# A change to a kernel

A Trainium2 kernel in Tile for eight cores. Each change is traced through the code before it is run; then its result is given, and at the end why.

## The inputs

From the reference program:

~~~python
D_MODEL = 2048
BATCH = 1
SEQ = 512
DEPTH = 2
GRID_W = 64
CTX_LEN = 256
HEAD_DIM = 128
Q_BLOCK = 128
ROPE_BASE = 10000.0
EPS = 1e-6
NEG_INF = -1e30
A_HEADS = 8
A_QK_DIM = 64
A_V_DIM = 128
B_HEADS = 8
B_KV_HEADS = 2
WINDOW = 128
NBAND = (WINDOW + Q_BLOCK - 1) // Q_BLOCK
PAD = NBAND * Q_BLOCK
BAND = (2 * NBAND + 1) * Q_BLOCK
C_HEADS = 8
C_KV_HEADS = 2
D_HEADS = 8
D_Q_RANK = 512
D_KV_RANK = 256
D_NOPE = 128
D_ROPE = 64
D_V = 128
A_Q = A_HEADS * 2 * A_QK_DIM
A_K = A_HEADS * 2 * A_QK_DIM
A_V = A_HEADS * A_V_DIM
A_IN = A_Q + A_K + A_V
B_Q = B_HEADS * HEAD_DIM
B_K = B_KV_HEADS * HEAD_DIM
B_V = B_KV_HEADS * HEAD_DIM
B_IN = B_Q + B_K + B_V
C_Q = C_HEADS * HEAD_DIM
C_K = C_KV_HEADS * HEAD_DIM
C_V = C_KV_HEADS * HEAD_DIM
C_IN = C_Q + C_K + C_V
D_IN = D_Q_RANK + D_KV_RANK + D_ROPE
MIX_WIDTH = A_HEADS * A_V_DIM + B_HEADS * HEAD_DIM
EVEN_IN = A_IN + B_IN + MIX_WIDTH
ODD_IN = C_IN + D_IN + MIX_WIDTH
N_EVEN = (DEPTH + 1) // 2
N_ODD = DEPTH // 2
def setup_float32(seed: int = 0) -> dict:
    key = jax.random.key(0)
    ks = jax.random.split(key, 23)
    n = lambda k, shape, s: jax.random.normal(k, shape, jnp.float32) * s
    gain = lambda k, shape: 1.0 + 0.02 * jax.random.normal(k, shape, jnp.float32)
    return {
        "x": n(ks[0], (BATCH, SEQ, D_MODEL), 1.0),
        "c": n(ks[1], (BATCH, D_MODEL), 1.0),
        "ctx": n(ks[2], (BATCH, CTX_LEN, D_MODEL), 1.0),
        "c_ctx": n(ks[3], (D_MODEL,), 1.0),
        "w_mod": n(ks[4], (DEPTH, D_MODEL, 3 * D_MODEL), 0.5 * D_MODEL ** -0.5),
        "b_mod": n(ks[5], (DEPTH, 3 * D_MODEL), 0.01),
        "norm_g": gain(ks[6], (DEPTH, D_MODEL)),
        "w_o": n(ks[7], (DEPTH, MIX_WIDTH, D_MODEL), MIX_WIDTH ** -0.5),
        "final_g": gain(ks[8], (D_MODEL,)),
        "e_w_in": n(ks[9], (N_EVEN, D_MODEL, EVEN_IN), D_MODEL ** -0.5),
        "a_lam_q1": n(ks[10], (N_EVEN, A_QK_DIM), 0.1),
        "a_lam_k1": n(ks[11], (N_EVEN, A_QK_DIM), 0.1),
        "a_lam_q2": n(ks[12], (N_EVEN, A_QK_DIM), 0.1),
        "a_lam_k2": n(ks[13], (N_EVEN, A_QK_DIM), 0.1),
        "a_sub_g": gain(ks[14], (N_EVEN, A_V_DIM)),
        "b_sink": n(ks[15], (N_EVEN, B_HEADS), 1.0),
        "o_w_in": n(ks[16], (N_ODD, D_MODEL, ODD_IN), D_MODEL ** -0.5),
        "c_q_g": gain(ks[17], (N_ODD, HEAD_DIM)),
        "c_k_g": gain(ks[18], (N_ODD, HEAD_DIM)),
        "d_q_a_g": gain(ks[19], (N_ODD, D_Q_RANK)),
        "d_kv_a_g": gain(ks[20], (N_ODD, D_KV_RANK)),
        "d_w_q_b": n(ks[21], (N_ODD, D_Q_RANK, D_HEADS * (D_NOPE + D_ROPE)), D_Q_RANK ** -0.5),
        "d_w_kv_b": n(ks[22], (N_ODD, D_KV_RANK, D_HEADS * (D_NOPE + D_V)), D_KV_RANK ** -0.5),
    }
def setup_float32(seed=0):
    import zlib
    import numpy as np
    out = dict(_drawn_inputs(seed))
    spreads = {}
    factors = {'b_mod': 8.0,
     'norm_g': 8.0,
     'final_g': 23.87,
     'a_lam_q1': 8.0,
     'a_lam_k1': 3.508,
     'a_lam_q2': 200.0,
     'a_lam_k2': 3.92,
     'a_sub_g': 8.0,
     'b_sink': 8.0,
     'c_q_g': 8.0,
     'c_k_g': 8.0,
     'd_q_a_g': 8.0,
     'd_kv_a_g': 8.0,
     'd_w_q_b': 5.155}
    for name, (base, spread) in spreads.items():
        noise = np.random.default_rng([zlib.crc32(name.encode()), seed]).standard_normal(out[name].shape)
        drawn = base * np.exp(spread * noise) if base else spread * noise
        out[name] = __import__('jax').numpy.asarray(drawn.astype(out[name].dtype))
    for name, factor in factors.items():
        out[name] = (out[name] * factor).astype(out[name].dtype)
    return out
def setup_inputs():
    return {k: jnp.asarray(v).astype(jnp.bfloat16) for k, v in setup_float32(0).items()}
~~~

## The kernel

This version passes the check below. Parts that the changes do not touch are left out, as marked.

~~~python
import math
import ml_dtypes
import numpy as np
import concourse.tile as tile
from concourse import bass, mybir
F32 = mybir.dt.float32
BF = mybir.dt.bfloat16
HF = mybir.dt.float16
ACT = mybir.ActivationFunctionType
ALU = mybir.AluOpType
AX = mybir.AxisListType
EPS = 1e-6
GROUPS = [list(range(8))]
MASKED = -1e30
def input_shard_spec():
    cores = ("core_a", "core_b", "hbm")
    return {
        "x": (None, None, cores),
        "ctx": (None, None, cores),
        "w_o": (None, None, cores),
        "norm_g": (None, cores),
        "final_g": (cores,),
    }
def _bc(a, d, n):
    shape = list(a.shape)
    shape[d] = n
    return a.broadcast_to(shape)
def _angles(dim):
    rows = 512 // 64
    row = np.repeat(np.arange(rows), 64).astype(np.float32)
    col = np.tile(np.arange(64), rows).astype(np.float32)
    n = dim // 4
    inv = (np.float32(10000.0) ** (-np.arange(n, dtype=np.float32) / np.float32(n))).astype(np.float32)
    ang = np.concatenate([row[:, None] * inv[None], col[:, None] * inv[None]], axis=-1)
    return np.cos(ang).astype(np.float32), np.sin(ang).astype(np.float32)
def _tables():
    c64, s64 = _angles(64)
    c128, s128 = _angles(128)
    full = np.concatenate([c64, s64, c128, s128], axis=1)
    own = np.zeros((8, 96, 192), np.float32)
    for r in range(8):
# ... lines 42 to 48 left out
    perm = np.zeros((128, 2, 128), np.float32)
    for i, h in enumerate((32, 64)):
        for m in range(128):
            if (m // h) % 2 == 0:
# ... lines 53 to 56 left out
def kernel(tc, ins, outs):
    nc = tc.nc
    out = outs[0]
    psp = nc.sync.partition_id()
    pdve = nc.vector.partition_id()
    tT, perm_np, own = _tables()
# ... lines 63 to 69 left out
    masks = np.stack([np.where(k >= q, 0.0, MASKED), np.where(k <= q, 0.0, MASKED)], 1).astype(np.float32)
    mask_d = nc.inline_tensor(masks.reshape(128, 256).astype(bf), "band")
    oc = np.zeros((98, 96), np.float32)
    oc[:96] = np.eye(96)
    oc[96, :64] = 1.0
    oc[97, 64:] = 1.0
    oc_d = nc.inline_tensor(oc, "own_const")
    from contextlib import ExitStack
    with ExitStack() as es:
        cp = es.enter_context(tc.sbuf_pool(name="const", bufs=1))
        wp = es.enter_context(tc.sbuf_pool(name="weights", bufs=1))
        ap = es.enter_context(tc.sbuf_pool(name="act", bufs=1))
        tp = es.enter_context(tc.sbuf_pool(name="tmp", bufs=2))
        sp = es.enter_context(tc.sbuf_pool(name="small", bufs=3))
        ppj = es.enter_context(tc.psum_pool(name="ppj", bufs=1))
        psc = es.enter_context(tc.psum_pool(name="psc", bufs=2))
        ptp = es.enter_context(tc.psum_pool(name="ptp", bufs=1))
        po = es.enter_context(tc.psum_pool(name="po", bufs=1))
        es.enter_context(tc.manual_schedule(engines={mybir.EngineType.PE, mybir.EngineType.SP}))
        def scores():
            return psc.tile([128, 1024], F32, name="sc")
        def pj():
            return ppj.tile([128, 1024], F32, name="pj")
        def tps(dt=HF):
            return ptp.tile([128, 1024], dt, name="tps")
        def ops():
            return po.tile([128, 512], F32, name="ops")
        def kslices(dst, src):
            nc.sync.dma_start(out=dst, in_=src.rearrange("(k p) n -> p k n", p=128))
        class Filler:
            def __init__(self, gens=()):
                self.gens = list(gens)
                self.post = []
            def add(self, *gens):
                self.gens.extend(gens)
            def later(self, n, fn):
                self.post.append([n, fn])
            def tick(self):
                for p in list(self.post):
                    p[0] -= 1
                    if p[0] <= 0:
                        self.post.remove(p)
                        p[1]()
            def run(self, n):
                for _ in range(n):
                    while self.gens:
                        try:
                            next(self.gens[0])
                            break
                        except StopIteration:
                            self.gens.pop(0)
                    self.tick()
            def drain(self):
                while self.gens or self.post:
                    self.run(1)
        cvec = cp.tile([128, 2, 16], BF, name="cvec")
        nc.scalar.dma_start(out=cvec[:, 0, :], in_=ins["c"][0].rearrange("(p k) -> p k", k=16))
        nc.scalar.dma_start(out=cvec[:, 1, :], in_=ins["c_ctx"][:].rearrange("(p k) -> p k", k=16))
        identb = cp.tile([128, 128], BF, name="identb")
        nc.scalar.dma_start(out=identb[:], in_=ident_d[:])
        vrow = ap.tile([100, 128], BF, name="kvs")
        nc.scalar.dma_start(out=vrow[0:96, :], in_=ins["b_mod"][:].rearrange("l (t p) -> (l t) p", p=128))
        nc.scalar.dma_start(out=vrow[96:100, :], in_=ins["norm_g"][:].rearrange("l (t p) -> (l t) p", p=128))
        def load_wm(name, parts):
            t = wp.tile([128, 16, len(parts), 256], BF, name=name)
            for i, (l, sec) in enumerate(parts):
                nc.sync.dma_start(
                    out=t[:, :, i, :],
                    in_=ins["w_mod"][l][:, bass.ds(psp * 256 + 2048 * sec, 256)].rearrange("(p k) n -> p k n", k=16))
            return t
        xnat = ap.tile([128, 6, 256], BF, name="xnat")
        nc.sync.dma_start(out=xnat[:, 0:4, :], in_=ins["x"][0].rearrange("(t p) n -> p t n", p=128))
        nc.sync.dma_start(out=xnat[:, 4:6, :], in_=ins["ctx"][0].rearrange("(t p) n -> p t n", p=128))
        wmA = [load_wm("t1", [(0, 0)]), load_wm("t6", [(0, 1)])]
        w0 = ins["e_w_in"][0]
        W0a = wp.tile([128, 16, 4, 128], BF, name="t4")
        def load_a(s):
            kslices(W0a[:, :, s, :], w0[:, bass.ds(psp * 128 + 1024 * s, 128)])
        load_a(2)
        load_a(0)
        ident = cp.tile([128, 128], HF, name="ident")
        nc.vector.tensor_copy(ident[:], identb[:])
        identf = cp.tile([128, 128], F32, name="identf")
        nc.vector.tensor_copy(identf[:], identb[:])
        onesb = cp.tile([128, 1], HF, name="onesb")
        nc.vector.memset(onesb[:], 1.0)
        onesf = cp.tile([128, 128], F32, name="onesf")
        nc.vector.memset(onesf[:], 1.0)
        mhalf = cp.tile([128, 8], F32, name="mhalf")
        nc.vector.memset(mhalf[:], -0.5)
        def rsqrt(dst, src):
            n = src.shape[1]
            nc.gpsimd.tensor_tensor(out=dst, in0=src, in1=mhalf[0:src.shape[0], 0:n], op=ALU.pow)
        def block(outs_, n, stream=None):
            return tc.collective(replica_groups=GROUPS, shared_outs=outs_, sems=n, stream=stream)
        def bcast(cc, i, dst, src, pat="R p f -> S p R f"):
            inc = cc.remote_dma_broadcast_einops(dst, src, remote_sem=cc.sems[i], repeat=pat)
            cc.wait_inc(cc.sems[i], inc, acquire=[dst])
        def allgather(dst, src, stream=None):
            with block([dst], 1, stream) as cc:
                bcast(cc, 0, dst, src)
        cth = cp.tile([128, 2, 16], F32, name="cth")
        nc.scalar.activation(cth[:], cvec[:], ACT.Tanh, scale=0.5)
        nc.vector.tensor_scalar(cth[:], cth[:], 0.5, 0.5, op0=ALU.mult, op1=ALU.add)
        nc.vector.tensor_tensor(out=cth[:], in0=cth[:], in1=cvec[:], op=ALU.mult)
        cs = cp.tile([128, 16, 2, 2], HF, name="cs")
        nc.vector.tensor_copy(cs[:, :, 0, :].rearrange("p k v -> p v k"), cth[:])
        nc.vector.tensor_tensor(out=cs[:, :, 1, :].rearrange("p k v -> p v k"), in0=cth[:],
                                in1=cs[:, :, 0, :].rearrange("p k v -> p v k"), op=ALU.subtract)
        vT = cp.tile([128, 100], F32, name="vT")
        bm = cp.tile([128, 6, 2], F32, name="bm")
        def load_vT():
            t_ = tps(BF)
            nc.tensor.transpose(t_[:, 0:100], vrow[:], identb[0:100, 0:100])
            nc.vector.tensor_copy(vT[:], t_[:, 0:100])
            nc.vector.tensor_copy(bm[:], vT[:, 0:96].rearrange("p (a j) -> p a j", j=16)[:, :, bass.ds(pdve * 2, 2)])
        modT = cp.tile([128, 12, 2], F32, name="modT")
        def mod_mm(ps, c0, wm, i, t):
            for k in range(16):
                nc.tensor.matmul(ps[:, c0:c0 + 4], lhsT=wm[:, k, i, 128 * t:128 * t + 128],
                                 rhs=cs[:, k].rearrange("p h v -> p (h v)"), start=(k == 0), stop=(k == 15))
        def mod_fin(ps, c0, j):
            m = sp.tile([128, 4], F32, name="mod_s")
            nc.vector.tensor_copy(m[:], ps[:, c0:c0 + 4])
            nc.vector.scalar_tensor_tensor(out=modT[:, j, :], in0=m[:, 0:2], scalar=bm[:, (j // 6) * 3 + j % 3, (j // 3) % 2:(j // 3) % 2 + 1], in1=m[:, 2:4],
                                           op0=ALU.add, op1=ALU.add)
        acol = cp.tile([128, 2, 2, 2], F32, name="acol")
        def mod_cols(l, t):
            nc.vector.tensor_scalar(acol[:, l, t, :], modT[:, l * 6 + t * 3 + 1, :], 1.0,
                                    vT[:, 96 + 2 * l + t:97 + 2 * l + t], op0=ALU.add, op1=ALU.mult)
        xT = ap.tile([128, 2, 768], F32, name="xT")
        sq = ap.tile([128, 2, 768], HF, name="sq")
# ... lines 202 to 207 left out
        def stats_send(cc, i, got, n):
            ps = scores()
            for d0 in range(0, n, 512):
                d1 = min(n, d0 + 512)
                for t in range(2):
                    nc.tensor.matmul(ps[0:1, d0:d1], lhsT=onesb[:], rhs=sq[:, t, d0:d1], start=(t == 0), stop=(t == 1))
            row = tp.tile([1, 768], F32, name="gth", bufs=1)
            nc.scalar.copy(row[:, 0:n], ps[0:1, 0:n])
            bcast(cc, i, got[:, 0:n], row[:, 0:n], "R v f -> S (R v) f")
        def stats_got():
            return tp.tile([8, 768], F32, name="rowg", bufs=1)
        def stats_rstd(got, n):
            ps = ops()
            for j in range(n // 128):
                nc.tensor.matmul(ps[:, j:j + 1], lhsT=got[:, 128 * j:128 * j + 128], rhs=onesf[0:8, 0:1],
                                 start=True, stop=True)
            m = sp.tile([128, 8], F32, name="rs_m")
            nc.vector.tensor_scalar(m[:, 0:n // 128], ps[:, 0:n // 128], 256.0 / 2048, EPS, op0=ALU.mult, op1=ALU.add)
            r = sp.tile([128, 8], F32, name="rs_r")
            rsqrt(r[:, 0:n // 128], m[:, 0:n // 128])
            return r
        rb = ap.tile([128, 768], F32, name="rb")
        oc = cp.tile([98, 96], F32, name="oc")
        lh2 = cp.tile([98, 96], F32, name="lh2")
        def rstd_bcast(got):
            r = stats_rstd(got, 768)
            dg = tp.tile([128, 6, 128], F32, name="u")
            nc.vector.tensor_tensor(out=dg[:], in0=_bc(identf[:].unsqueeze(1), 1, 6), in1=_bc(r[:, 0:6].unsqueeze(2), 2, 128),
                                    op=ALU.mult)
            ps = pj()
            for j in range(6):
                nc.tensor.matmul(ps[:, 128 * j:128 * j + 128], lhsT=onesf[:], rhs=dg[:, j, :], start=True, stop=True)
            nc.scalar.copy(rb[:], ps[:, 0:768])
            rbo = tp.tile([98, 96], F32, name="rbo", bufs=1)
            nc.gpsimd.memset(rbo[96:98, :], 1.0)
            nc.vector.tensor_copy(rbo[0:96, 0:64], rb[0:96, bass.ds(pdve * 64, 64)])
            nc.vector.tensor_copy(rbo[0:96, 64:96], rb[0:96, bass.ds(pdve * 32 + 512, 32)])
            nc.vector.tensor_tensor(out=lh2[:], in0=oc[:], in1=rbo[:], op=ALU.mult)
        def new_hs(name):
            return ap.tile([128, 2, 770], HF, name=name)
        def put_h(hs, l, t):
            nc.vector.tensor_scalar(hs[:, t, 0:512], xT[:, t, 0:512], acol[:, l, t, 0:1], None, op0=ALU.mult)
            nc.scalar.activation(hs[:, t, 512:768], xT[:, t, 512:768], ACT.Copy, scale=acol[:, l, t, 1:2])
            nc.gpsimd.tensor_copy(hs[:, t, 768:770], modT[:, l * 6 + t * 3, :])
        def put_lo(lo, hs, l, t):
            for v, (a, b) in enumerate([(0, 512), (512, 768)]):
                nc.vector.scalar_tensor_tensor(out=lo[:, t, a:b], in0=xT[:, t, a:b], scalar=acol[:, l, t, v:v + 1],
                                               in1=hs[:, t, a:b], op0=ALU.mult, op1=ALU.subtract)
            nc.gpsimd.tensor_tensor(out=lo[:, t, 768:770], in0=modT[:, l * 6 + t * 3, :], in1=hs[:, t, 768:770],
                                    op=ALU.subtract)
        psm = ops()
        hs = new_hs("hs")
        hl = new_hs("hown2")
        got0 = stats_got()
        hgs = [ap.tile([128, 8, 770], HF, name="big%d" % t) for t in range(2)]
        hlo = wp.tile([128, 2, 8, 770], HF, name="lo")
        with block([got0[:], hgs[0][:], hgs[1][:], hlo[:]], 5) as cc:
            stats_send(cc, 0, got0, 768)
            for sec in range(2):
                mod_mm(psm, 4 * sec, wmA[sec], 0, 0)
# ... lines 268 to 272 left out
                put_h(hs, 0, t)
                bcast(cc, 1 + t, hgs[t][:], hs[:, t, :])
                if t == 0:
                    for sec in range(2):
                        mod_mm(psm, 8 + 4 * sec, wmA[sec], 0, 1)
            for t in range(2):
                put_lo(hl, hs, 0, t)
                bcast(cc, 3 + t, hlo[:, t], hl[:, t, :])
        HI = [hgs[0][:], hgs[1][:]]
        LO = [hlo[:, 0], hlo[:, 1]]
        perm = cp.tile([128, 2, 128], F32, name="perm")
        nc.sync.dma_start(out=perm[:], in_=perm_d[:].rearrange("p (t n) -> p t n", t=2))
        townt = cp.tile([96, 192], F32, name="townt")
        nc.sync.dma_start(out=townt[:], in_=own_d[bass.ds(psp * 96, 96), :])
        nc.sync.dma_start(out=oc[:], in_=oc_d[:])
        tabT = cp.tile([128, 4, 512], F32, name="tabT")
        nc.sync.dma_start(out=tabT[0:1, 0, 0:8].bitcast(HF)[:, 0:8], in_=hgs[1][0:1, 0, 0:8])
        load_a(1)
        nc.sync.dma_start(out=tabT[:], in_=full_d[:].rearrange("p (t n) -> p t n", t=4))
        later = [(0, 2), (1, 2), (1, 0), (1, 1)]
        wml = [load_wm("t1", [later[0]])]
        W0g = wp.tile([128, 16, 2, 128], BF, name="t6")
        for s in range(2):
            kslices(W0g[:, :, s, :], w0[:, bass.ds(psp * 128 + 4608 + 1024 * s, 128)])
        wml.append(load_wm("t1", [later[1]]))
        load_a(3)
        W0v = wp.tile([128, 16, 256], BF, name="wo0")
        kslices(W0v[:], w0[:, 4352:4608])
        wml.append(load_wm("t1", [later[2]]))
        lamv = cp.tile([128, 4, 64], BF, name="lamv")
        for i, nm in enumerate(["a_lam_q1", "a_lam_k1", "a_lam_q2", "a_lam_k2"]):
            nc.sync.dma_start(out=lamv[:, i, :], in_=_bc(ins[nm][0:1, :], 0, 128))
        sinkb = cp.tile([128, 1], BF, name="sinkb")
        nc.sync.dma_start(out=sinkb[:], in_=_bc(ins["b_sink"][0:1, bass.ds(psp, 1)], 0, 128))
        subg = cp.tile([128, 1], BF, name="subg")
        nc.sync.dma_start(out=subg[:], in_=ins["a_sub_g"][0].rearrange("(p o) -> p o", o=1))
        mask = cp.tile([128, 256], BF, name="mask")
        nc.sync.dma_start(out=mask[:], in_=mask_d[:])
        wml.append(load_wm("t1", [later[3]]))
        W0k = wp.tile([128, 16, 256], BF, name="t1")
        kslices(W0k[:], w0[:, 4096:4352])
        rstd_bcast(got0)
        def rope(dst, src, cos, sin, g, h):
            p = src.shape[0]
            ta = tp.tile([128, 256], F32, name="ropea", bufs=1)
            tb = tp.tile([128, 256], F32, name="ropeb", bufs=1)
            va = ta[0:p, 0:g * 2 * h].rearrange("p (g t f) -> p g t f", g=g, t=2)
            vb = tb[0:p, 0:g * 2 * h].rearrange("p (g t f) -> p g t f", g=g, t=2)
            nc.vector.tensor_tensor(out=va, in0=src,
                                    in1=_bc(_bc(cos.unsqueeze(1).unsqueeze(1), 1, g), 2, 2), op=ALU.mult)
            sb = _bc(sin.unsqueeze(1), 1, g)
            nc.vector.scalar_tensor_tensor(out=vb[:, :, 0, :], in0=src[:, :, 1, :], scalar=-1.0, in1=sb,
                                           op0=ALU.mult, op1=ALU.mult)
            nc.vector.tensor_tensor(out=vb[:, :, 1, :], in0=src[:, :, 0, :], in1=sb, op=ALU.mult)
            nc.gpsimd.tensor_tensor(out=dst, in0=va, in1=vb, op=ALU.add)
        def rope_mm(src, kind, p=128):
            ps = ops()
            nc.tensor.matmul(ps[0:p, :], lhsT=perm[0:p, kind, 0:p], rhs=src, start=True, stop=True)
            return ps
        def ropeT(dst, src, ps, kind, p=128, scale=1.0):
            qc = tp.tile([128, 512], F32, name="rqc", bufs=1)
            qs = tp.tile([128, 512], F32, name="rqs", bufs=1)
            nc.vector.scalar_tensor_tensor(out=qc[0:p, :], in0=src, scalar=scale, in1=tabT[0:p, 2 * kind, :],
                                           op0=ALU.mult, op1=ALU.mult)
            nc.vector.scalar_tensor_tensor(out=qs[0:p, :], in0=ps[0:p, :], scalar=scale, in1=tabT[0:p, 2 * kind + 1, :],
                                           op0=ALU.mult, op1=ALU.mult)
            nc.gpsimd.tensor_tensor(out=dst, in0=qc[0:p, :], in1=qs[0:p, :], op=ALU.add)
        def project(s, parts, W, n):
            last = len(parts) - 1
            for i, h in enumerate(parts):
                for R in range(8):
                    a, z, k = (i == 0 and R == 0), (i == last and R == 7), 2 * R + i % 2
                    nc.tensor.matmul(s[:, 0:512], lhsT=W(k), rhs=h[:, R, 0:512], start=a, stop=z)
                    if n > 512:
                        nc.tensor.matmul(s[:, 512:n + 2], lhsT=W(k), rhs=h[:, R, 512:n + 2], start=a, stop=z)
                    else:
                        nc.tensor.matmul(s[:, 512:514], lhsT=W(k), rhs=h[:, R, 768:770], start=a, stop=z)
                    yield
        def denorm(s, n):
            bcols = sp.tile([128, 2], F32, name="bc")
            nc.vector.tensor_copy(bcols[:], s[:, n:n + 2])
            u = tp.tile([128, 768], F32, name="u")
            nc.vector.tensor_tensor(out=u[:, 0:n], in0=s[:, 0:n], in1=rb[:, 0:n], op=ALU.mult)
            nc.scalar.activation(u[:, 0:512], u[:, 0:512], ACT.Identity, bias=bcols[:, 0:1])
            if n > 512:
                nc.vector.tensor_scalar(u[:, 512:n], u[:, 512:n], bcols[:, 1:2], None, op0=ALU.add)
            return u
        fill = Filler()
        qkT = ap.tile([128, 3, 2, 768], HF, name="qkT")
        vA = ap.tile([128, 6, 128], HF, name="vA")
        gT = ap.tile([128, 2, 768], HF, name="gT")
        SB = 128 ** -0.5
        def gen_v():
            s = scores()
            yield from project(s, HI, lambda k: W0a[:, k, 2, :], 768)
            u = denorm(s, 768)
            raw = tp.tile([128, 768], HF, name="raw", bufs=1)
            nc.scalar.copy(raw[:], u[:])
            def post():
                t_ = tps()
                for j in range(6):
                    nc.tensor.transpose(t_[:, 128 * j:128 * j + 128], raw[:, 128 * j:128 * j + 128], ident[:])
                nc.scalar.copy(vA[:], t_[:, 0:768].rearrange("p (j n) -> p j n", n=128))
            fill.later(10, post)
        def gen_qk(pool, w, slot, kind, scale):
            s = pool()
            yield from project(s, HI + LO, lambda k: W0a[:, k, w, :], 768)
            u = denorm(s, 768)
            def post():
                ropeT(u[:, 0:512], u[:, 0:512], rope_mm(u[:, 0:512], kind), kind, scale=scale)
                nc.gpsimd.tensor_scalar(u[:, 512:768], u[:, 512:768], scale, None, op0=ALU.mult)
                nc.scalar.copy(qkT[:, slot, 0, :], u[:])
                nc.vector.tensor_tensor(out=qkT[:, slot, 1, :], in0=u[:], in1=qkT[:, slot, 0, :], op=ALU.subtract)
            fill.later(6, post)
        def gen_gate(W, h, hg, n):
            s = pj()
            yield from project(s, hg, lambda k: W[:, k, h, :], n)
            u = denorm(s, n)
            th = tp.tile([128, 768], HF, name="gth", bufs=1)
            nc.scalar.activation(th[:, 0:n], u[:, 0:n], ACT.Tanh, scale=0.5)
            nc.vector.scalar_tensor_tensor(out=gT[:, h, 0:n], in0=th[:, 0:n], scalar=1.0, in1=u[:, 0:n],
                                           op0=ALU.add, op1=ALU.mult)
        def own_slices(parts, name, eng):
            o = ap.tile([128, 2, 8, 98], HF, name=name)
            for t in range(2):
                nc.vector.tensor_copy(o[:, t, :, 0:64], parts[t][:, :, bass.ds(pdve * 64, 64)])
                nc.vector.tensor_copy(o[:, t, :, 64:96], parts[t][:, :, bass.ds(pdve * 32 + 512, 32)])
                nc.vector.tensor_copy(o[:, t, :, 96:98], parts[t][:, :, 768:770])
            return o
        kvg_t = []
        def gen_mod(i):
            l, sec = later[i]
            ps = ops()
            for t in range(2):
                mod_mm(ps, 4 * t, wml[i], 0, t)
                yield
            for t in range(2):
                mod_fin(ps, 4 * t, l * 6 + t * 3 + sec)
            if i == 3:
                for t in range(2):
                    mod_cols(1, t)
        def gen_own0():
            hi = own_slices(HI, "hown", 0)
            lo = own_slices(LO, "hown2", 1)
            s = pj()
            for i, h in enumerate((hi, lo)):
                for t in range(2):
                    for R in range(8):
                        nc.tensor.matmul(s[0:98, 0:256], lhsT=h[:, t, R, :], rhs=W0k[:, 2 * R + t, :],
                                         start=(i == t == R == 0), stop=(i == t == 1 and R == 7))
                        if R % 2:
                            yield
            for t in range(2):
                for R in range(8):
                    nc.tensor.matmul(s[0:98, 256:512], lhsT=hi[:, t, R, :], rhs=W0v[:, 2 * R + t, :],
                                     start=(t == R == 0), stop=(t == 1 and R == 7))
                    if R % 2:
                        yield
            ssb = tp.tile([128, 512], F32, name="rqc", bufs=1)
            nc.scalar.copy(ssb[0:98, :], s[0:98, 0:512])
            def post():
                ps = ops()
                nc.tensor.matmul(ps[0:96, :], lhsT=lh2[:], rhs=ssb[0:98, :], start=True, stop=True)
                kf = tp.tile([96, 256], F32, name="ckn", bufs=1)
                rope(kf[:].rearrange("p (g t f) -> p g t f", g=2, t=2),
                     ps[0:96, 0:256].rearrange("p (g t f) -> p g t f", g=2, t=2),
                     townt[:, 64:128], townt[:, 128:192], 2, 64)
                kvn = tp.tile([96, 768], HF, name="nat", bufs=1)
                nc.scalar.copy(kvn[:, 512:768], ps[0:96, 256:512])
                nc.scalar.copy(kvn[:, 0:256], kf[:])
                nc.vector.tensor_tensor(out=kvn[:, 256:512], in0=kf[:], in1=kvn[:, 0:256], op=ALU.subtract)
                def post2():
                    t_ = tps()
                    for j in range(6):
                        nc.tensor.transpose(t_[:, 96 * j:96 * j + 96], kvn[:, 128 * j:128 * j + 128], ident[0:96, 0:96])
                    kvs = ap.tile([128, 576], HF, name="kvs")
                    nc.scalar.copy(kvs[:], t_[:, 0:576])
                    kvg = ap.tile([128, 8, 576], HF, name="kvg")
                    kvg_t.append(kvg)
                    allgather(kvg[:], kvs[:], "kv")
                fill.later(10, post2)
            fill.later(3, post)
        lamp = cp.tile([128, 2, 64], F32, name="lamp")
        lams = cp.tile([128, 2], F32, name="lams")
        for i in range(2):
            nc.vector.tensor_tensor(out=lamp[:, i, :], in0=lamv[:, 2 * i, :], in1=lamv[:, 2 * i + 1, :], op=ALU.mult)
        nc.vector.reduce_sum(out=lams[:], in_=lamp[:], axis=AX.X)
        lame = cp.tile([128, 2], F32, name="lame")
        nc.scalar.activation(lame[:], lams[:], ACT.Exp)
        nlam = cp.tile([128, 1], F32, name="nlam")
        nc.vector.tensor_tensor(out=nlam[:], in0=lame[:, 1:2], in1=lame[:, 0:1], op=ALU.subtract)
        nc.vector.tensor_scalar(nlam[:], nlam[:], -0.2, None, op0=ALU.add)
        sink = cp.tile([128, 2], F32, name="sink")
        nc.vector.tensor_copy(sink[:, 0:1], sinkb[:])
        nc.vector.tensor_scalar(sink[:, 1:2], sinkb[:], -1.0, None, op0=ALU.mult)
        kap = cp.tile([128, 4], F32, name="kap")
        nc.vector.tensor_scalar(kap[:, 0:1], nlam[:], -1.0, nlam[:], op0=ALU.mult, op1=ALU.max)
        nc.vector.tensor_scalar(kap[:, 0:1], kap[:, 0:1], 1.0, None, op0=ALU.add)
        nc.vector.reciprocal(kap[:, 1:2], kap[:, 0:1])
        nc.vector.tensor_tensor(out=kap[:, 2:3], in0=kap[:, 1:2], in1=nlam[:], op=ALU.mult)
        nc.vector.tensor_scalar(kap[:, 3:4], kap[:, 1:2], kap[:, 1:2], 128 * EPS, op0=ALU.mult, op1=ALU.mult)
        sg = cp.tile([128, 1], F32, name="sg")
        nc.vector.tensor_scalar(sg[:], subg[:], 0.8 * 0.5, None, op0=ALU.mult)
        ysrc = ap.tile([128, 2, 768], HF, name="hs")
        def softmax(s_view, n, sinkcol=None, scale=1.0):
            nm = sp.tile([128, 1], F32, name="nm")
            nc.vector.tensor_reduce(out=nm[:], in_=s_view, axis=AX.X if len(s_view.shape) == 2 else AX.XY,
                                    op=ALU.max, negate=True)
            if sinkcol is not None:
                nc.vector.tensor_scalar(nm[:], nm[:], sinkcol[:, 1:2], None, op0=ALU.min)
            if not isinstance(scale, float):
                nc.vector.tensor_scalar(nm[:], nm[:], scale, None, op0=ALU.mult)
            P = tp.tile([128, 768], HF, name="P", bufs=3)
            sm = sp.tile([128, 1], F32, name="sm")
            pv = P[:, 0:n]
            if len(s_view.shape) == 3:
                pv = pv.rearrange("p (a b) -> p a b", a=s_view.shape[1])
            nc.scalar.activation(pv, s_view, ACT.Exp, bias=nm[:], scale=scale, accum_out=sm[:])
            if sinkcol is not None:
                es_ = sp.tile([128, 1], F32, name="es_")
                nc.scalar.activation(es_[:], sinkcol[:, 0:1], ACT.Exp, bias=nm[:])
                nc.vector.tensor_tensor(out=sm[:], in0=sm[:], in1=es_[:], op=ALU.add)
            return P, sm
        flip = [0]
        def evac(dst, src):
            flip[0] ^= 1
            if flip[0]:
                nc.vector.tensor_copy(dst, src)
            else:
                nc.scalar.copy(dst, src)
        def put_y(ti, h, src, scal):
            nc.vector.scalar_tensor_tensor(out=ysrc[:, h, 128 * ti:128 * ti + 128], in0=src, scalar=scal,
                                           in1=gT[:, h, 128 * ti:128 * ti + 128], op0=ALU.mult, op1=ALU.mult)
        def A_scores(ti):
            qc = slice(128 * ti, 128 * ti + 128)
            segs = [(0, 0, 512), (512, 512, 256)] if ti < 4 else [(0, 512, 256)]
            n = 768 if ti < 4 else 256
            ss = [scores(), scores()]
            for i, (a, b) in enumerate([(0, 0), (0, 1), (1, 0)]):
                for d0, k0, w in segs:
                    for m in range(2):
                        pr = slice(64 * m, 64 * m + 64)
                        nc.tensor.matmul(ss[m][:, d0:d0 + w], lhsT=qkT[pr, 0, a, qc], rhs=qkT[pr, 1, b, k0:k0 + w],
                                         start=(i == 0), stop=(i == 2))
            Ps = [softmax(ss[m][:, 0:n], n) for m in range(2)]
            (P1, s1), (P2, s2) = Ps
            r1 = sp.tile([128, 1], F32, name="r1")
            nc.vector.reciprocal(r1[:], s1[:])
            nc.vector.tensor_scalar(P1[:, 0:n], P1[:, 0:n], r1[:], kap[:, 1:2], op0=ALU.mult, op1=ALU.mult)
            r2 = sp.tile([128, 1], F32, name="r2")
            nc.vector.reciprocal(r2[:], s2[:])
            nc.vector.tensor_scalar(r2[:], r2[:], kap[:, 2:3], None, op0=ALU.mult)
            nc.vector.scalar_tensor_tensor(out=P1[:, 0:n], in0=P2[:, 0:n], scalar=r2[:], in1=P1[:, 0:n],
                                           op0=ALU.mult, op1=ALU.add)
            return P1, n
        def p_transposes(P, n, kp):
            nk = n // kp
            t_ = tps()
            for j in range(nk):
                nc.tensor.transpose(t_[0:kp, 128 * j:128 * j + 128], P[:, kp * j:kp * j + kp], ident[:])
            PT = tp.tile([128, 1024], HF, name="PT")
            evac(PT[0:kp, 0:128 * nk], t_[0:kp, 0:128 * nk])
            return PT, nk
        def A_values(ti, PT, nk):
# ... lines 537 to 541 left out
            junk = tp.tile([128, 128], HF, name="junk")
            ss = sp.tile([128, 1], F32, name="ss")
            nc.scalar.activation(junk[:], o[:, 0:128], ACT.Square, scale=0.0625, accum_out=ss[:])
            e = sp.tile([128, 1], F32, name="e")
            nc.vector.tensor_scalar(e[:], ss[:], 256.0 / 128, kap[:, 3:4], op0=ALU.mult, op1=ALU.add)
            rs = sp.tile([128, 1], F32, name="rs")
            rsqrt(rs[:], e[:])
            y = tp.tile([128, 128], HF, name="y")
            nc.vector.tensor_scalar(y[:], o[:, 0:128], rs[:], None, op0=ALU.mult)
            return y
        def A_out(ti, y):
            t2 = tps()
            nc.tensor.transpose(t2[:, 0:128], y[:], ident[:])
            put_y(ti, 0, t2[:, 0:128], sg[:])
        def v_out(PT, nk, kp, vparts):
            o = ops()
            for j in range(nk):
                nc.tensor.matmul(o[:, 0:128], lhsT=vparts[j], rhs=PT[0:kp, 128 * j:128 * j + 128],
                                 start=(j == 0), stop=(j == nk - 1))
            return o
        fill.add(gen_v(), gen_mod(0), gen_qk(scores, 0, 0, 0, 0.125), gen_mod(1), gen_qk(scores, 1, 1, 0, 1.0),
                 gen_mod(2), gen_gate(W0g, 0, HI, 768), gen_mod(3), gen_own0(), gen_qk(pj, 3, 2, 1, SB),
                 gen_gate(W0g, 1, HI, 768))
        fill.run(16 + 32 + 32 + 17 + 8)
        P = {0: A_scores(0)}
        for ti in range(6):
            a, b, c = (8, 6, 5) if ti < 4 else (6, 4, 3)
            fill.run(a)
            if ti < 5:
                P[ti + 1] = A_scores(ti + 1)
            PT, nk = p_transposes(*P.pop(ti), 128)
            fill.run(b)
            y = A_values(ti, PT, nk)
            fill.run(c)
            A_out(ti, y)
        fill.drain()
        ygs = [ap.tile([128, 8, 768], HF, name="big%d" % h) for h in range(2)]
        yblock = block([ygs[0][:], ygs[1][:]], 2)
        cc = yblock.__enter__()
        bcast(cc, 0, ygs[0][:], ysrc[:, 0, :])
        wo0 = wp.tile([128, 16, 256], BF, name="wo0")
        kslices(wo0[:], ins["w_o"][0])
        w1 = ins["o_w_in"][0]
        W1b = wp.tile([128, 16, 384], BF, name="t4")
        W1x = wp.tile([128, 16, 832], BF, name="lo")
        kslices(W1b[:, :, 128:384], w1[:, 1280:1536])
        kslices(W1x[:, :, 0:512], w1[:, 1536:2048])
        kslices(W1x[:, :, 512:832], w1[:, 2048:2368])
        kslices(W1b[:, :, 0:128], w1[:, bass.ds(psp * 128, 128)])
        W1g = wp.tile([128, 16, 2, 128], BF, name="t6")
        for s in range(2):
            kslices(W1g[:, :, s, :], w1[:, bass.ds(psp * 128 + 2368 + 1024 * s, 128)])
        wqb = wp.tile([128, 4, 192], BF, name="wqb")
        kslices(wqb[:], ins["d_w_q_b"][0][:, bass.ds(psp * 192, 192)])
        wkvb = wp.tile([128, 2, 256], BF, name="wkvb")
        kslices(wkvb[:], ins["d_w_kv_b"][0][:, bass.ds(psp * 256, 256)])
        W1ck = wp.tile([128, 16, 256], BF, name="t1")
        kslices(W1ck[:], w1[:, 1024:1280])
        gqb = cp.tile([128, 1], BF, name="gqb")
        nc.sync.dma_start(out=gqb[:], in_=ins["c_q_g"][0].rearrange("(p o) -> p o", o=1))
        gqc = cp.tile([128, 1], F32, name="gqc")
        nc.vector.tensor_copy(gqc[:], gqb[:])
        gk = cp.tile([96, 128], BF, name="gk")
        nc.sync.dma_start(out=gk[:], in_=_bc(ins["c_k_g"][0:1, :], 0, 96))
        gqa = cp.tile([96, 512], BF, name="gqa")
        nc.sync.dma_start(out=gqa[:], in_=_bc(ins["d_q_a_g"][0:1, :], 0, 96))
        gkva = cp.tile([96, 256], BF, name="gkva")
        nc.sync.dma_start(out=gkva[:], in_=_bc(ins["d_kv_a_g"][0:1, :], 0, 96))
        fg = cp.tile([128, 256], BF, name="fg")
        nc.sync.dma_start(out=fg[:], in_=_bc(ins["final_g"][:].rearrange("(o n) -> o n", o=1), 0, 128))
        kvg0 = kvg_t[0][:]
        kTB = ap.tile([128, 768], HF, name="kTB")
        kTBl = ap.tile([128, 768], HF, name="kTBl")
        vTB = ap.tile([128, 768], HF, name="vTB")
        head = pdve // 4
        for dst, j0 in ((kTB, 0), (kTBl, 2), (vTB, 4)):
            nc.vector.tensor_copy(dst[:, 0:512].rearrange("p (r n) -> p r n", n=64),
                                  kvg0[:, :, bass.ds(head * 96 + 96 * j0, 64)])
            nc.vector.tensor_copy(dst[:, 512:768].rearrange("p (r n) -> p r n", n=32),
                                  kvg0[:, :, bass.ds(head * 96 + 96 * j0 + 64, 32)])
        vB = ap.tile([128, 6, 128], HF, name="vB")
        t_ = tps()
# ... lines 624 to 626 left out
        def B_scores(ti):
# ... lines 628 to 630 left out
            if ti < 4:
                a, b = max(0, ti - 1), min(4, ti + 2)
                tiles = list(range(a, b)) + [4, 5]
                for j, kt in enumerate(tiles):
                    edge = kt < 4 and kt != ti
                    for i, (q, kk) in enumerate(pairs):
                        nc.tensor.matmul(s[:, 128 * j:128 * j + 128], lhsT=qkT[:, 2, q, qc],
                                         rhs=kk[:, 128 * kt:128 * kt + 128], start=(i == 0), stop=(i == 2 and not edge))
                    if edge:
                        mk = mask[:, 0:128] if kt < ti else mask[:, 128:256]
                        nc.tensor.matmul(s[:, 128 * j:128 * j + 128], lhsT=identb[:], rhs=mk, start=False, stop=True)
            else:
                tiles = [4, 5]
                for i, (q, kk) in enumerate(pairs):
                    nc.tensor.matmul(s[:, 0:256], lhsT=qkT[:, 2, q, qc], rhs=kk[:, 512:768], start=(i == 0), stop=(i == 2))
            n = 128 * len(tiles)
            P, sm = softmax(s[:, 0:n], n, sink)
            r = sp.tile([128, 1], F32, name="rB")
            nc.vector.reciprocal(r[:], sm[:])
            nc.vector.tensor_scalar(P[:, 0:n], P[:, 0:n], r[:], None, op0=ALU.mult)
            return (P, n), tiles
        def gen_oproj(s, wo, yg, half, t, n):
            for R in range(8):
                i = 8 * half + R
                for d0 in range(0, n, 512):
                    d1 = min(n, d0 + 512)
                    nc.tensor.matmul(s[:, d0:d1], lhsT=wo[:, i, 128 * t:128 * t + 128], rhs=yg[:, R, d0:d1],
                                     start=(i == 0), stop=(i == 15))
                yield
        P = {0: B_scores(0)}
        for ti in range(6):
# ... lines 662 to 664 left out
            PT, nk = p_transposes(*p, 128)
            fill.run(2)
            o = v_out(PT, nk, 128, [vB[:, kt, :] for kt in tiles])
            put_y(ti, 1, o[:, 0:128], 0.5)
        fill.drain()
        bcast(cc, 1, ygs[1][:], ysrc[:, 1, :])
        yblock.__exit__(None, None, None)
# ... lines 672 to 679 left out
        for t in range(2):
            for v, (a, b) in enumerate([(0, 512), (512, 768)]):
                nc.vector.scalar_tensor_tensor(out=xT[:, t, a:b], in0=so[t][:, a:b], scalar=modT[:, 3 * t + 2, v:v + 1],
                                               in1=xT[:, t, a:b], op0=ALU.mult, op1=ALU.add)
            put_h(hs, 1, t)
            nc.scalar.activation(sq[:, t, :], xT[:, t, :], ACT.Square, scale=0.0625)
            hgs.append(ap.tile([128, 8, 770], HF, name="big%d" % t))
# ... lines 687 to 690 left out
        HI = [hgs[0][:], hgs[1][:]]
# ... lines 692 to 695 left out
        def own_mm(part, ts):
            ps, a, b, W = own_parts[part]
            for t in ts:
                for R in range(8):
                    nc.tensor.matmul(ps[0:98, a:b], lhsT=hown[:, t, R, :], rhs=W(2 * R + t),
                                     start=(t == R == 0), stop=(t == 1 and R == 7))
        for part, ts in ((0, [0]), (2, [0]), (3, [0]), (0, [1]), (1, [0, 1]), (2, [1]), (3, [1])):
            own_mm(part, ts)
        ssb = tp.tile([98, 1344], HF, name="u")
        nc.scalar.copy(ssb[:, 0:512], sB[0:98, 0:512])
        nc.vector.tensor_copy(ssb[:, 512:1344], sA[0:98, 0:832])
        rstd_bcast(got1)
        lh2h = cp.tile([98, 96], HF, name="lh2h")
        nc.vector.tensor_copy(lh2h[:], lh2[:])
        def gen_cq():
# ... lines 711 to 713 left out
            qsq = tp.tile([128, 512], HF, name="gth", bufs=1)
            nc.scalar.activation(qsq[:], u[:, 0:512], ACT.Square, scale=0.0625)
            nc.vector.tensor_scalar(u[:, 0:512], u[:, 0:512], gqc[:], None, op0=ALU.mult)
            def post():
                ropeT(qTC, u[:, 0:512], rope_mm(u[:, 0:512], 1), 1)
                pst = ops()
                for ti in range(4):
                    nc.tensor.matmul(pst[:, ti:ti + 1], lhsT=qsq[:, 128 * ti:128 * ti + 128], rhs=onesb[:],
                                     start=True, stop=True)
                stq = sp.tile([128, 4], F32, name="stq")
                nc.vector.tensor_scalar(stq[:], pst[:, 0:4], 256.0, 128 * EPS, op0=ALU.mult, op1=ALU.add)
                rsqrt(rq[:], stq[:])
            fill.later(8, post)
        rq = cp.tile([128, 4], F32, name="rq")
        q1T = ap.tile([128, 3, 768], HF, name="qkT")
        qTC, qTD, qpT = q1T[:, 0, 0:512], q1T[:, 1, 0:512], q1T[0:64, 2, 0:512]
        gT = ap.tile([128, 2, 768], HF, name="gT")
        fill.add(gen_cq(), gen_gate(W1g, 0, HI, 512), gen_gate(W1g, 1, HI, 512))
        fill.run(6)
        nc.tensor.matmul(sB[0:96, 0:512], lhsT=lh2h[:], rhs=ssb[:, 0:512], start=True, stop=True)
        nc.tensor.matmul(sA[0:96, 0:512], lhsT=lh2h[:], rhs=ssb[:, 512:1024], start=True, stop=True)
        nc.tensor.matmul(sA[0:96, 512:832], lhsT=lh2h[:], rhs=ssb[:, 1024:1344], start=True, stop=True)
        pq, pk, pc = sA[:, 0:512], sA[:, 512:832], sB
        st = sp.tile([96, 4], F32, name="st")
        jk = tp.tile([96, 512], HF, name="gth", bufs=1)
        nc.scalar.activation(jk[:], pq[0:96, :], ACT.Square, scale=512 ** -0.5, accum_out=st[:, 0:1])
        nc.scalar.activation(jk[:, 0:256], pk[0:96, 0:256], ACT.Square, scale=256 ** -0.5, accum_out=st[:, 1:2])
        for h in range(2):
            nc.scalar.activation(jk[:, 0:128], pc[0:96, 128 * h:128 * h + 128], ACT.Square, scale=128 ** -0.5,
                                 accum_out=st[:, 2 + h:3 + h])
        nc.vector.tensor_scalar(st[:], st[:], EPS, None, op0=ALU.add)
        rst = sp.tile([96, 4], F32, name="rst")
        rsqrt(rst[:], st[:])
        nat = tp.tile([96, 1344], HF, name="nat", bufs=1)
# ... lines 748 to 751 left out
        ckn = tp.tile([96, 256], F32, name="ckn", bufs=1)
# ... lines 753 to 758 left out
        rope(nat[:, 1280:1344].rearrange("p (g t f) -> p g t f", g=1, t=2),
             pk[0:96, 256:320].rearrange("p (g t f) -> p g t f", g=1, t=2), townt[:, 0:32], townt[:, 32:64], 1, 32)
        fill.run(10)
        t_ = tps()
        for j in range(4):
            nc.tensor.transpose(t_[:, 96 * j:96 * j + 96], nat[:, 768 + 128 * j:896 + 128 * j], ident[0:96, 0:96])
        kvs1 = ap.tile([128, 384], HF, name="kvs")
        nc.scalar.copy(kvs1[:], t_[:, 0:384])
        kvg1 = ap.tile([128, 8, 384], HF, name="kvgc")
        kvg = ap.tile([128, 8, 544], HF, name="kvg")
# ... lines 769 to 778 left out
        kvs2 = ap.tile([128, 544], HF, name="kvs2")
# ... lines 780 to 783 left out
        lat.__exit__(None, None, None)
        fill.drain()
        kTC = ap.tile([128, 768], HF, name="kTB")
        vTC = ap.tile([128, 768], HF, name="vTB")
        for dst, c0 in ((kTC, 0), (vTC, 192)):
            nc.vector.tensor_copy(dst[:].rearrange("p (r n) -> p r n", n=96), kvg1[:, :, bass.ds(head * 96 + c0, 96)])
        vC = ap.tile([96, 8, 128], HF, name="vA")
        t_ = tps()
# ... lines 792 to 794 left out
        SD = 192 ** -0.5
        kTD = ap.tile([128, 8, 96], HF, name="kTD")
        vD = ap.tile([96, 8, 128], HF, name="vB")
        def gen_D():
# ... lines 799 to 807 left out
            praw = tp.tile([128, 768], F32, name="u")
# ... lines 809 to 828 left out
        ysrc1 = ap.tile([128, 2, 512], HF, name="hs")
        def put_y1(ti, h, src):
            nc.vector.scalar_tensor_tensor(
                out=ysrc1[:, h, 128 * ti:128 * ti + 128], in0=src, scalar=0.5,
                in1=gT[:, h, 128 * ti:128 * ti + 128], op0=ALU.mult, op1=ALU.mult)
        def normalise(P, sm):
            r = sp.tile([128, 1], F32, name="rB")
            nc.vector.reciprocal(r[:], sm[:])
            nc.vector.tensor_scalar(P[:, 0:768], P[:, 0:768], r[:], None, op0=ALU.mult)
            return P, 768
        def C_scores(ti):
            s = scores()
            for d0, w in ((0, 512), (512, 256)):
                nc.tensor.matmul(s[:, d0:d0 + w], lhsT=qTC[:, 128 * ti:128 * ti + 128], rhs=kTC[:, d0:d0 + w],
                                 start=True, stop=True)
            return normalise(*softmax(s[:, 0:768], 768, scale=rq[:, ti:ti + 1]))
        def D_scores(ti):
# ... lines 846 to 852 left out
            nm = sp.tile([128, 1], F32, name="nm")
            nc.vector.tensor_reduce(out=nm[:], in_=sv, axis=AX.XY, op=ALU.max, negate=True)
            nc.vector.tensor_scalar(nm[:], nm[:], SD, None, op0=ALU.mult)
            P = tp.tile([128, 768], HF, name="P", bufs=3)
            sm = sp.tile([128, 1], F32, name="sm")
            nc.scalar.activation(P[:].rearrange("p (a b) -> p a b", a=2), sv, ACT.Exp, bias=nm[:], scale=SD,
                                 accum_out=sm[:])
            return normalise(P, sm)
        wo1 = wp.tile([128, 16, 256], BF, name="wo0")
        kslices(wo1[:], ins["w_o"][1])
        yg1 = [ap.tile([128, 8, 512], HF, name="big%d" % h) for h in range(2)]
        got2 = stats_got()
        fin = wp.tile([128, 2, 8, 512], BF, name="lo")
        last = block([yg1[0][:], yg1[1][:], got2[:], fin[:]], 5)
        cc = last.__enter__()
        fill.add(gen_D())
        steps = [(C_scores, vC, 0, t) for t in range(4)] + [(D_scores, vD, 1, t) for t in range(4)]
        P = {0: C_scores(0)}
        for i, (f, v, h, ti) in enumerate(steps):
            if i == 3:
                fill.drain()
# ... lines 874 to 888 left out
        x2 = ap.tile([128, 2, 512], F32, name="kvg")
# ... lines 890 to 900 left out
        ob = ap.tile([128, 4, 256], BF, name="xnat")
# ... lines 902 to 916 left out
~~~

## The check

Each version is built for the chip and then run in the instruction-level simulator with its race detector on. The run must end, and the outputs must be finite and agree with the reference within bounds. A version can fail by a data race, a semaphore race, a deadlock, NaN or inf, wrong values, a read of memory that it has not written, or a refusal by the build. The simulator fills memory that was never written with NaN and refuses most reads of bytes that still belong to an earlier tile. Tile gives a tile its slot at its first write; tiles of one tag take their slots in the order in which the code first writes them, while other ready work may be reordered; a deadlock over slots is found when the kernel is built.

## Change 1, to the kernel above

~~~diff
--- before.py
+++ after.py
@@ -85,7 +85,7 @@
         psc = es.enter_context(tc.psum_pool(name="psc", bufs=2))
         ptp = es.enter_context(tc.psum_pool(name="ptp", bufs=1))
         po = es.enter_context(tc.psum_pool(name="po", bufs=1))
-        es.enter_context(tc.manual_schedule(engines={mybir.EngineType.PE, mybir.EngineType.SP}))
+        es.enter_context(tc.manual_schedule())
         def scores():
             return psc.tile([128, 1024], F32, name="sc")
         def pj():
@@ -311,7 +311,6 @@
         wml.append(load_wm("t1", [later[3]]))
         W0k = wp.tile([128, 16, 256], BF, name="t1")
         kslices(W0k[:], w0[:, 4096:4352])
-        rstd_bcast(got0)
         def rope(dst, src, cos, sin, g, h):
             p = src.shape[0]
             ta = tp.tile([128, 256], F32, name="ropea", bufs=1)
@@ -562,7 +561,9 @@
         fill.add(gen_v(), gen_mod(0), gen_qk(scores, 0, 0, 0, 0.125), gen_mod(1), gen_qk(scores, 1, 1, 0, 1.0),
                  gen_mod(2), gen_gate(W0g, 0, HI, 768), gen_mod(3), gen_own0(), gen_qk(pj, 3, 2, 1, SB),
                  gen_gate(W0g, 1, HI, 768))
-        fill.run(16 + 32 + 32 + 17 + 8)
+        fill.run(10)
+        rstd_bcast(got0)
+        fill.run(6 + 32 + 32 + 17 + 8)
         P = {0: A_scores(0)}
         for ti in range(6):
             a, b, c = (8, 6, 5) if ti < 4 else (6, 4, 3)
~~~

### Trace

1. The diff, hunk by hunk.
   - Hunk 1: `tc.manual_schedule(engines={PE, SP})` becomes `tc.manual_schedule()`. No buffer changes. The explicit restriction to two queues goes, so ACT, DVE and Pool instructions are also kept in code order if the bare call covers every engine.
   - Hunk 2: `rstd_bcast(got0)` is removed from after the `W0k` load. It touches `ops`, `pj`, tag `u`, `rb`, `rbo`, `lh2`, `rs_m` and `rs_r`.
   - Hunk 3: `fill.run(16 + 32 + 32 + 17 + 8)` becomes `fill.run(10)`, `rstd_bcast(got0)`, `fill.run(6 + 32 + 32 + 17 + 8)`.

2. Filler count. Old: 16+32+32+17+8 = 105. New: 10+6+32+32+17+8 = 105. `gen_v` yields 16 times (2 parts x 8 R), so ten steps cover all R of `HI[0]` and R = 0, 1 of `HI[1]`. `denorm` runs only on the 17th `next`. The count is unchanged.

3. Is `rb` read before its moved write? `denorm` reads `rb[:, 0:n]`, first at step 17. `nc.scalar.copy(rb[:], ps[0:128...])`, in the code `nc.scalar.copy(rb[:], ps[:, 0:768])`, is now after step 10. `lh2` is read in the post of `gen_own0`, much later. `got0` is tag `rowg`, and the next such tile belongs to the second layer. Writers precede readers.

4. PSUM at the new place. `gen_v` holds one of two `sc` tiles (4 KiB, two banks) with its group open. `rstd_bcast` takes `ops` and `pj`, which are other banks, so its `start=True` clears nothing of `gen_v`. `psm`, the earlier `ops` tile, is read by `mod_fin` inside the first block. Tag `u`: `dg` comes first, then `gen_v`'s `u`, as before. This closes.

5. What does code order on DVE now imply? Between the definitions and `fill.run(10)` stand immediate instructions:
   `nc.vector.tensor_tensor(out=lamp[:, i, :], in0=lamv[:, 2 * i, :], in1=lamv[:, 2 * i + 1, :], op=ALU.mult)`, then `sink` from `sinkb`, then `sg` from `subg`. Under code order these precede every DVE instruction of `rstd_bcast` and of the generators. When is `lamv` filled?

6. The SP queue, in code order, for tag `t1` in `wp` (bufs=1, one slot):
   - `wml[0]` load: waits for `wmA[0]`, whose readers (`mod_mm(psm, ...)`) lie in the first block. It proceeds.
   - `W0g` loads, tag `t6`: wait for `wmA[1]`, also the first block. They proceed.
   - `wml[1]` load: needs the slot of `wml[0]`, whose reader is `gen_mod(0)` on PE.
   - `load_a(3)` and `W0v` follow.
   - `wml[2]` load: needs `wml[1]` released, which is read by `gen_mod(1)`.
   - only then `nc.sync.dma_start(out=lamv[:, i, :], ...)`, followed by `sinkb`, `subg`, `mask`.
   SP is in code order before and after the change, so `lamv` is issued only after PE has finished `gen_mod(1)`.

7. Can PE reach `gen_mod(1)` while DVE sits at `lamp`? PE order: ten steps of `gen_v` (need `W0a` sections and `HI`, all present), then the `stats_rstd` matmuls on `got0`, then `nc.tensor.matmul(ps[:, 128 * j:...], lhsT=onesf[:], rhs=dg[:, j, :], ...)`. `dg` is written by `nc.vector.tensor_tensor(out=dg[:], ...)`, which follows `lamp` in DVE's code order. PE stops there, with six steps of `gen_v` and all of `gen_mod(0)` behind it.

8. The cycle: DVE `lamp` waits for the `lamv` DMA; SP waits at `wml[1]` for `gen_mod(0)`; PE waits for `dg`; `dg` waits behind `lamp` on DVE. Would it vanish if `rstd_bcast` stood earlier? Even then `gen_mod(1)` takes the only `ops` slot, held by `gen_mod(0)` until `mod_fin` copies it on DVE, again behind `lamp`. So the cycle does not hang on one edge.

9. Why did the earlier version escape? DVE was not in the `engines` set, so the scheduler could put `dg` and `mod_fin` ahead of the unready `lamp`. That freedom is what hunk 1 removes. The Trainium skill's PSUM page describes the VectorE queue as strict FIFO, so nothing in hardware lets a later instruction pass the blocked one.

10. Remaining places. The same stall holds ACT at `lame` (`ACT.Exp` of `lams`), ahead of `rb`'s copy. Remote broadcasts are alike on all cores and each send is written before its wait, so no separate cross-core cycle shows. The left-out lines play no part in the cycle.

11. Weighing. Hunks 2 and 3 are harmless in order of data and in PSUM. Hunk 1 puts DVE in code order, and the printed lines then form a closed wait among DVE, SP and PE on every schedule. It involves a slot wait, so it should be met already when the kernel is built, before any value is computed. The one reservation is that the default of `manual_schedule()` is taken to mean all engines. The forecast is a deadlock.

Verdict before the run: it deadlocks (chance of passing: 6 in 100).

### Result

The version deadlocked.

~~~text
concourse.bass_interp.DeadlockException: Deadlock detected!
Tile t1_324 (needed by I-325, InstDMACopy from kernel.py::136) is waiting for a slot of tag 't1' (without tag= or offset=, a tile's tag is its name) of pool 'weights' (bufs=1); all of that tag's slots are held by t1_319.
If the tiles on a line above must be live at the same time, raise bufs= for their tag or give some of them another tag.
Core 0, ins I-326, InstDMACopy from kernel.py::98 deadlocked waiting for instruction I-325, InstDMACopy from kernel.py::136 to start in instruction I-326
Core 0, ins I-328, InstDMACopy from kernel.py::98 deadlocked waiting for instruction I-326, InstDMACopy from kernel.py::98 to start in instruction I-328
Core 0, ins I-330, InstDMACopy from kernel.py::136 deadlocked waiting for instruction I-326, InstDMACopy from kernel.py::98 to start in instruction I-330
Core 0, ins I-330, InstDMACopy from kernel.py::136 deadlocked waiting for instruction I-328, InstDMACopy from kernel.py::98 to start in instruction I-330
Core 0, ins I-330, InstDMACopy from kernel.py::136 deadlocked waiting for instruction I-325, InstDMACopy from kernel.py::136 to start in instruction I-330
Core 0, ins I-332, InstDMACopy from kernel.py::304 deadlocked waiting for instruction I-330, InstDMACopy from kernel.py::136 to start in instruction I-332
Core 0, ins I-333, InstDMACopy from kernel.py::304 deadlocked waiting for instruction I-332, InstDMACopy from kernel.py::304 to start in instruction I-333
Core 0, ins I-334, InstDMACopy from kernel.py::304 deadlocked waiting for instruction I-333, InstDMACopy from kernel.py::304 to start in instruction I-334
Core 0, ins I-337, InstDMACopy from kernel.py::306 deadlocked waiting for instruction I-335, InstDMACopy from kernels/tile_own_d58b76
~~~

## Trying a fix

Steps 5 to 8 found this: t1_324 (I-325) is `wml[1]`, t1_319 is `wml[0]`, and the `lamv` loads (line 304) queue behind them while DVE is stopped at `lamp`. Issuing `lamv`, `sinkb` and `subg` before `wml` frees DVE and keeps `manual_schedule()`. The message is cut at I-337.

~~~diff
--- before.py
+++ after.py
@@ -290,4 +290,11 @@
         load_a(1)
         nc.sync.dma_start(out=tabT[:], in_=full_d[:].rearrange("p (t n) -> p t n", t=4))
+        lamv = cp.tile([128, 4, 64], BF, name="lamv")
+        for i, nm in enumerate(["a_lam_q1", "a_lam_k1", "a_lam_q2", "a_lam_k2"]):
+            nc.sync.dma_start(out=lamv[:, i, :], in_=_bc(ins[nm][0:1, :], 0, 128))
+        sinkb = cp.tile([128, 1], BF, name="sinkb")
+        nc.sync.dma_start(out=sinkb[:], in_=_bc(ins["b_sink"][0:1, bass.ds(psp, 1)], 0, 128))
+        subg = cp.tile([128, 1], BF, name="subg")
+        nc.sync.dma_start(out=subg[:], in_=ins["a_sub_g"][0].rearrange("(p o) -> p o", o=1))
         later = [(0, 2), (1, 2), (1, 0), (1, 1)]
         wml = [load_wm("t1", [later[0]])]
@@ -300,11 +307,4 @@
         kslices(W0v[:], w0[:, 4352:4608])
         wml.append(load_wm("t1", [later[2]]))
-        lamv = cp.tile([128, 4, 64], BF, name="lamv")
-        for i, nm in enumerate(["a_lam_q1", "a_lam_k1", "a_lam_q2", "a_lam_k2"]):
-            nc.sync.dma_start(out=lamv[:, i, :], in_=_bc(ins[nm][0:1, :], 0, 128))
-        sinkb = cp.tile([128, 1], BF, name="sinkb")
-        nc.sync.dma_start(out=sinkb[:], in_=_bc(ins["b_sink"][0:1, bass.ds(psp, 1)], 0, 128))
-        subg = cp.tile([128, 1], BF, name="subg")
-        nc.sync.dma_start(out=subg[:], in_=ins["a_sub_g"][0].rearrange("(p o) -> p o", o=1))
         mask = cp.tile([128, 256], BF, name="mask")
         nc.sync.dma_start(out=mask[:], in_=mask_d[:])
~~~

The six moved loads write `const` tiles with their own names, so they wait for no `t1` slot and the space total is unchanged. DVE then passes `lamp`, `sink` and `sg`; `dg` and `mod_fin` follow, and PE releases each `wml` tile in turn. The counted filler steps keep every `ops` tile free before a post takes it. The remaining risk is a second code-order wait in the left-out lines of the second layer. Chance of passing: 83 in 100.

The patched version passed the check.

The run bears out the cure: with `lamv`, `sinkb` and `subg` loaded before the `wml` tiles, the build orders every instruction and the check passes; the patched version was not run on a chip. All three hunks of the change stay, and nothing of it is given up. `mask` still queues behind `wml[2]`, harmlessly, since `B_scores` reads it much later. Moving the `lamp` block below the filler steps instead was not tried.

## Why change 1 failed

The rule: on queues held to code order, a wait that only later code meets, such as `wml[1]`'s on `gen_mod(0)`, is safe only if nothing on the way to that code needs a load queued behind the waiting one. It follows from one slot for `t1` and code order on SP, PE and VectorE. Before the change VectorE was outside `engines={...}`, and `rstd_bcast` preceded `lamp` in the code.

On a chip. The build stops while the instructions are being ordered, so no program exists and nothing reaches a chip.

The trace in hindsight. Steps 6 to 8 decide it. Step 9 is false for one edge: "could put `dg` and `mod_fin` ahead of the unready `lamp`". Before the change `rstd_bcast(got0)` already preceded `lamp`, and hunks 2 and 3 moved it behind; the instructions that needed that freedom were `mod_fin` and `gen_v`'s `denorm`, both after `lamp` in the code; the transposes of `raw`, which follow that `denorm`, stand on PE before `gen_mod(1)`. Step 8's second path, through `mod_fin` and the single `ops` slot, remains sound in the code, not run. Step 4's remark on `psm` rests partly on left-out lines. The failure and the pass of the patched version, which moves only loads, agree with step 11's reading that the default covers VectorE.

To carry over. When a change fixes more engines to code order, follow each early read of a loaded tile back through the load queue: check that no load ahead of it waits for a slot whose release needs the reading instruction itself or one that stands behind it on its engine.
